# A change to a kernel

A Trainium2 kernel in Tile. Each change is traced through the code before it is run; then its result is given, and at the end why.

## The inputs

From the reference program:

~~~python
D_MODEL = 1024
BATCH = 1
SEQ = 256
DEPTH = 2
GRID_W = 64
CTX_LEN = 256
RWKV_HEADS = 8
RWKV_HEAD_DIM = 64
RWKV_WIDTH = RWKV_HEADS * RWKV_HEAD_DIM
DECAY_LORA = 64
AAA_LORA = 64
GN_EPS = 64e-5
NA_HEADS = 8
NA_HEAD_DIM = 64
NA_WIDTH = NA_HEADS * NA_HEAD_DIM
NA_WIN_R = 8
NA_WIN_C = 16
DIFF_HEADS = 4
DIFF_QK_DIM = 64
DIFF_V_DIM = 2 * DIFF_QK_DIM
DIFF_WIDTH = DIFF_HEADS * DIFF_V_DIM
Q_BLOCK = 128
ROPE_THETA = 10000.0
SUBLN_EPS = 1e-5
N_BRANCH = 3
BRANCH_WIDTH = 512
RMS_EPS = 1e-6
NEG_INF = -1e30
RWKV_SHIFT_WIDTH = 3 * RWKV_WIDTH + 2 * DECAY_LORA + 2 * AAA_LORA
DIFF_QKV_WIDTH = 2 * (DIFF_HEADS * 2 * DIFF_QK_DIM) + DIFF_WIDTH
IN_SIZES = (RWKV_SHIFT_WIDTH, RWKV_WIDTH,
            3 * NA_WIDTH, NA_WIDTH,
            DIFF_QKV_WIDTH, DIFF_WIDTH,
            N_BRANCH * D_MODEL)
D_IN = sum(IN_SIZES)
kernel_name = "hybrid_rwkv7_natten_diffattn_parallel_block"
_drawn_inputs = setup_inputs
def setup_inputs(seed: int = 0) -> dict:
    key = jax.random.key(seed)
    ks = jax.random.split(key, 26)
    f32 = jnp.float32
    D, L = D_MODEL, DEPTH
    nrm = lambda k, shape, s: jax.random.normal(k, shape, f32) * s
    return {
        "x": nrm(ks[0], (BATCH, SEQ, D), 1.0),
        "c": nrm(ks[1], (BATCH, D), 1.0),
        "ctx": nrm(ks[2], (BATCH, CTX_LEN, D), 1.0),
        "c_ctx": nrm(ks[3], (D,), 1.0),
        "w_mod": nrm(ks[4], (L, D, 3 * D), 0.5 * D ** -0.5),
        "b_mod": nrm(ks[5], (L, 3 * D), 0.02),
        "g_pre": 1.0 + nrm(ks[6], (L, D), 0.05),
        "g_post": 1.0 + nrm(ks[7], (L, D), 0.05),
        "w_in": nrm(ks[8], (L, D, D_IN), D ** -0.5),
        "shift_mu": jax.random.uniform(ks[9], (L, 2, RWKV_SHIFT_WIDTH), f32, 0.0, 0.5),
        "k_k": 0.85 + nrm(ks[10], (L, RWKV_WIDTH), 0.05),
        "k_a": 1.0 + nrm(ks[11], (L, RWKV_WIDTH), 0.05),
        "r_k": nrm(ks[12], (L, RWKV_HEADS, RWKV_HEAD_DIM), 0.1),
        "w0": jax.random.uniform(ks[13], (L, 2, RWKV_WIDTH), f32, -6.0, -1.0),
        "w_up": nrm(ks[14], (L, 2, DECAY_LORA, RWKV_WIDTH), 0.1),
        "a0": nrm(ks[15], (L, 2, RWKV_WIDTH), 0.1),
        "a_up": nrm(ks[16], (L, 2, AAA_LORA, RWKV_WIDTH), 0.5 * AAA_LORA ** -0.5),
        "ln_x_g": 1.0 + nrm(ks[17], (L, RWKV_WIDTH), 0.05),
        "ln_x_b": nrm(ks[18], (L, RWKV_WIDTH), 0.02),
        "rpb": nrm(ks[19], (L, NA_HEADS, 2 * NA_WIN_R - 1, 2 * NA_WIN_C - 1), 0.1),
        "lam_q": nrm(ks[20], (L, 2, DIFF_QK_DIM), 0.1),
        "lam_k": nrm(ks[21], (L, 2, DIFF_QK_DIM), 0.1),
        "diff_subln": 1.0 + nrm(ks[22], (L, DIFF_V_DIM), 0.05),
        "w_branch": nrm(ks[23], (L, N_BRANCH, BRANCH_WIDTH, D), BRANCH_WIDTH ** -0.5),
        "w_out": nrm(ks[24], (L, D, D), D ** -0.5),
    }
def setup_inputs(seed=0):
    import zlib
    import numpy as np
    out = dict(_drawn_inputs(seed))
    spreads = {}
    factors = {'g_post': 2.711,
     'a0': 4.408,
     'ln_x_g': 3.565,
     'ln_x_b': 8.0,
     'rpb': 41.576,
     'lam_k': 4.978,
     'diff_subln': 5.38}
    for name, (base, spread) in spreads.items():
        noise = np.random.default_rng([zlib.crc32(name.encode()), seed]).standard_normal(out[name].shape)
        drawn = base * np.exp(spread * noise) if base else spread * noise
        out[name] = __import__('jax').numpy.asarray(drawn.astype(out[name].dtype))
    for name, factor in factors.items():
        out[name] = (out[name] * factor).astype(out[name].dtype)
    return out
~~~

## The kernel

This version passes the check below. Parts that the changes do not touch are left out, as marked.

~~~python
import math
from contextlib import ExitStack
import numpy as np
import concourse.bass as bass
import concourse.tile as tile
from concourse import mybir
from concourse._compat import with_exitstack
F32 = mybir.dt.float32
F32R = mybir.dt.float32r
I32 = mybir.dt.int32
AF = mybir.ActivationFunctionType
ALU = mybir.AluOpType
AX = mybir.AxisListType
PSUM = bass.MemoryType.PSUM
DRAM = bass.MemoryType.DRAM
L = 2
NX = 256
T = 512
GN_EPS = 64e-5
SUBLN_EPS = 1e-5
RMS_EPS = 1e-6
NEG = -1e30
DECAY = math.exp(-0.5)
PCOL = {}
# ... lines 25 to 29 left out
NPC = _n
CCOL = {}
# ... lines 32 to 36 left out
NCC = _n
def _constants():
    p = np.arange(128)
    c = np.zeros((128, NCC), np.float32)
    def put(name, a):
        c[:, CCOL[name][0]:CCOL[name][1]] = a
# ... lines 43 to 49 left out
    tok = np.arange(NX)
    inv = np.float32(10000.0) ** (-np.arange(0, 32, 2, dtype=np.float32) / np.float32(32))
    ar = (tok // 64).astype(np.float32)[:, None] * inv
    ac = (tok % 64).astype(np.float32)[:, None] * inv
    ang = np.concatenate([ar, ar, ac, ac], -1).T
    rot = np.zeros((128, 128), np.float32)
# ... lines 56 to 62 left out
    cs = np.concatenate([np.tile(np.cos(ang), (2, 1)), np.tile(np.sin(ang), (2, 1))], 1)
    return c, cs
def _layout(x, c, ctx, c_ctx, w_mod, b_mod, g_pre, g_post, w_in, shift_mu, k_k, k_a, r_k,
            w0, w_up, a0, a_up, ln_x_g, ln_x_b, rpb, lam_q, lam_k, diff_subln, w_branch, w_out):
    A = np.asarray
    out = {}
    out["xt"] = np.concatenate([A(x)[0], A(ctx)[0]], 0)
    out["cv"] = np.stack([A(c)[0], A(c_ctx)], -1).reshape(8, 128, 2).transpose(1, 0, 2)
    def chunks(w, kc, nc_):
        l, r, cc = w.shape
        return w.reshape(l, r // (128 * kc), kc, 128, cc // nc_, nc_).transpose(0, 4, 1, 3, 2, 5)
# ... lines 74 to 76 left out
    out["wg"] = wm[:, :, :, 2].reshape(L, 8, 128, 2, 2, 256).transpose(0, 1, 3, 2, 4, 5)
    out["wi"] = chunks(A(w_in), 2, 256)
    wb = A(w_branch).reshape(L, 3, 2, 2, 128, 4, 256).transpose(0, 1, 5, 2, 4, 3, 6)
    out["wb"] = wb
    out["wo"] = chunks(A(w_out), 2, 256)
    def col(a):
        a = A(a).reshape(L, -1)
        return a.reshape(L, -1, 128).transpose(0, 2, 1)
# ... lines 85 to 90 left out
    b2 = np.broadcast_to(b2, (L, 2, 2, 32, 4, 128)).reshape(L, 128, 512)
    wide = lambda a: np.broadcast_to(a.reshape(L, 4, 1, 256), (L, 4, 32, 256)).reshape(L, 128, 256)
    out["rows"] = np.concatenate([b2, wide(bm[:, 2]), wide(A(g_post))], 2)
    out["lam"] = np.broadcast_to(
        np.concatenate([A(lam_q).reshape(L, 1, 128), A(lam_k).reshape(L, 1, 128)], 2), (L, 128, 256))
    twice = lambda w: np.concatenate([A(w).reshape(L, 2, 64, 2, 256).transpose(0, 3, 2, 1, 4)] * 2, 2)
    out["wup"], out["aup"] = twice(w_up), twice(a_up)
    ci = np.arange(64)
    cs = np.clip(ci - 8, 0, 48)
    ok = (ci[None] >= cs[:, None]) & (ci[None] < cs[:, None] + 16)
    ri = np.arange(4)
    dr = ri[None] - ri[:, None] + 7
    dc = np.clip(ci[None] - ci[:, None], -15, 15) + 15
    g = A(rpb)[:, :, dr[:, None, :, None], dc[None, :, None, :]]
    g = np.where(ok[None, None, None, :, None, :], g, np.float32(NEG))
    out["nb"] = g.reshape(L, 4, 2, 2, 128, 256).transpose(0, 3, 1, 4, 2, 5)
    out["cst"], out["cos"] = _constants()
    return {k: np.ascontiguousarray(v, dtype=np.float32) for k, v in out.items()}
NSLOT = 52
class K:
    def __init__(self, tc, io, out):
        self.tc, self.nc, self.io, self.out = tc, tc.nc, io, out
        self.n = 0
        self.have = {}
        self.in_order = False
        self.yl = [dict(inv=(59.8, 32.75), qq=(6, 9.66), step=(6, 6), na=(2.5, 1.19), diff=(0.8, 2.9),
                        A=(0, 0), B=(0, 4), G=(0, 0), C=(5.6, 7.2)),
                   dict(inv=(25.5, 54), qq=(6, 6.9), step=(6, 6), na=(0, 2.3), diff=(4.72, 8.12),
                        A=(0, 0), B=(0, 0), G=(0, 0), C=(8, 8))]
    def count(self):
        self.n += 1
        return self.n
    def slot(self, shape=(128, 512), dt=F32):
        self.n += 1
        return self.slab.tile(list(shape), dt, tag="k", name=f"k{self.n}")
    def small(self, w, dt=F32):
        self.n += 1
        return self.smp.tile([128, w], dt, tag=f"s{w}", bufs={1: 16, 8: 8}.get(w, 5), name=f"s{self.n}")
    def ps(self, tag, shape=(128, 512)):
        self.n += 1
        return self.psp.tile(list(shape), F32, tag=tag, bufs=self.psb.get(tag, 2), name=f"{tag}{self.n}")
    def act(self, out, in_, func=AF.Copy, **kw):
        return self.nc.scalar.activation(out=out, in_=in_, func=func, **kw)
    def dma(self, eng, out, in_):
        return eng.dma_start(out=out, in_=in_)
    def mset(self, eng, ap, v):
        return eng.memset(ap, v)
    def rcp(self, out, in_):
        return self.nc.vector.reciprocal(out=out, in_=in_)
    def cp(self, out, in_):
        return self.nc.vector.tensor_copy(out, in_)
    def red(self, out, in_, op, **kw):
        return self.nc.vector.tensor_reduce(out=out, in_=in_, axis=AX.X, op=op, **kw)
    def vtr(self, out, in_):
        return self.nc.vector.transpose(out=out, in_=in_)
    def tt(self, out, a, b, op, eng=None):
        return (eng or self.nc.vector).tensor_tensor(out=out, in0=a, in1=b, op=op)
    def ts(self, out, a, s1, s2=None, op0=ALU.mult, op1=None, eng=None):
        kw = dict(op1=op1) if op1 is not None else {}
        return (eng or self.nc.vector).tensor_scalar(out=out, in0=a, scalar1=s1, scalar2=s2, op0=op0, **kw)
    def stt(self, out, a, s, b, op0, op1):
        return self.nc.vector.scalar_tensor_tensor(out=out, in0=a, scalar=s, in1=b, op0=op0, op1=op1)
    def mm(self, out, lhsT, rhs, start=True, stop=True):
        return self.nc.tensor.matmul(out, lhsT=lhsT, rhs=rhs, start=start, stop=stop)
    def tr(self, out, in_):
        k = in_.shape[0]
        return self.nc.tensor.transpose(out, in_, self.ident[0:k, 0:k])
    def rsqrt(self, v, n, scale, eps, op=ALU.add, rows=128):
        a, b, y, t = (self.small(n) for _ in range(4))
        self.ts(a, v, scale, eps, ALU.mult, op)
        self.ts(y.bitcast(I32), a.bitcast(I32), -0.5, float(0x5F3759DF), ALU.mult, ALU.add)
        self.ts(b, a, -0.5 * 0.375 ** 3)
        self.tt(t, y, y, ALU.mult)
        self.tt(t, t, a, ALU.mult)
        self.stt(t, t, -10.0 / 3.0, t, ALU.add, ALU.mult)
        self.stt(y, t, 5.0, y, ALU.add, ALU.mult)
        self.tt(t, y, y, ALU.mult)
        self.tt(t, t, b, ALU.mult)
        self.stt(y, t, 1.5 * 0.375, y, ALU.add, ALU.mult)
        return y
    def chunk(self, ap, slab=False):
        self.n += 1
        w = self.slot() if slab else self.wr.tile([128, 512], F32, tag="wr", name=f"wr{self.n}")
        ins = self.dma(self.nc.sync, w, ap.rearrange("p a b -> p (a b)"))
        if self.in_order:
            self.tc.keep_in_program_order(ins)
        return w
    def split(self, ap):
        w = self.chunk(ap)
        h = self.wh.tile([128, 512], F32R, tag="wh", name=f"wh{self.n}")
        lo = self.wl.tile([128, 512], F32R, tag="wl", name=f"wl{self.n}")
        self.act(h, w)
        self.tt(lo, w, h.bitcast(F32), ALU.subtract)
        return (h.rearrange("p (a b) -> p a b", a=2), lo.rearrange("p (a b) -> p a b", a=2))
    def split_act(self, src, dhi, dlo, scale=None):
        if scale is None:
            self.act(dhi, src)
            self.tt(dlo, src, dhi.bitcast(F32), ALU.subtract)
        else:
            self.act(dhi, src, scale=scale)
            self.stt(dlo, src, scale, dhi.bitcast(F32), ALU.mult, ALU.subtract)
    def mm3(self, out, lh, rh, start, stop):
        self.mm(out, lh[0], rh[0], start, False)
        self.mm(out, lh[0], rh[1], False, False)
        self.mm(out, lh[1], rh[0], False, stop)
    def z_part(self, w, kh, p, j, c0, n):
        for k in range(2):
            kk = 2 * kh + k
            self.mm3(p[j], [a[:, k, 128 * j:128 * j + 128] for a in w],
                     [h[kk][:, c0:c0 + n] for h in self.h], kk == 0, kk == 7)
    def skewed(self, l, c, part, us):
        w = []
        for kh in range(4):
            w.append(self.split(self.io["wi"][l, c, kh]))
            part(w[kh], kh, 0)
            if kh:
                part(w[kh - 1], kh - 1, 1)
            if kh < 3:
                yield us
        part(w[3], 3, 1)
    def z_pair(self, l, c, c0, n):
        p = [self.ps("z", (128, n)) for _ in range(2)]
        yield from self.skewed(l, c, lambda w, kh, j: self.z_part(w, kh, p, j, c0, n), n * 0.0051)
        return p
    def z_tok(self, l, c, dst, off):
        p = [self.ps("z", (128, 2, 256)) for _ in range(2)]
        def part(w, kh, j):
            for t in range(2):
                for k in range(2):
                    kk = 2 * kh + k
                    c0 = 256 * j + 128 * t
                    self.mm3(p[j][:, t, :], [h[kk][:, c0:c0 + 128] for h in self.h],
                             [a[:, k, :] for a in w], kk == 0 and t == 0, kk == 7 and t == 1)
        yield from self.skewed(l, c, part, 2.6)
        for t in range(2):
            o = self.gs.tile([128, 2, 256], F32, tag="gs", name=f"gs{self.count()}_{t}")
            self.act(o, p[t])
            self.dma(self.nc.sync, dst[:, 2 * t:2 * t + 2, off:off + 256], o)
        yield 2.6
    def z_feat(self, l, c, n, dst, scale=1.0):
        p = yield from self.z_pair(l, c, 0, n)
        ts, store = self.stages(n)
        for j in range(2):
            self.act(ts[j], p[j], scale=scale)
        store(dst[:, :, :n])
        yield n * 0.0102
    def params(self, l):
        pc = self.par.tile([128, NPC], F32, tag="pc", bufs=2, name=f"pc{l}")
        self.dma(self.nc.gpsimd, pc, self.io["pc"][l])
        P = {k: pc[:, a:b] for k, (a, b) in PCOL.items()}
        P["dv"] = self.par.tile([128, 64], F32, tag="dv", bufs=2, name=f"dv{l}")
        return P
    def derived(self, l, P):
        d = P["dv"]
        late = self.tc.keep_in_program_order
        P["mu1"] = d[:, 0:14]
        late(self.tt(P["mu1"], P["mup"], P["mun"], ALU.add))
        late(self.ts(P["mu1"], P["mu1"], -1.0, 1.0, ALU.mult, ALU.add))
        P["kkh"] = d[:, 14:18]
        late(self.ts(P["kkh"], P["kk"], 0.5))
        P["ka2"] = d[:, 18:22]
        late(self.ts(P["ka2"], P["ka"], 0.5))
        P["ka1"] = d[:, 22:26]
        late(self.ts(P["ka1"], P["ka"], -0.5, 1.0, ALU.mult, ALU.add))
        P["a0h"] = d[:, 26:34]
        late(self.ts(P["a0h"], P["a0"], 0.5))
        P["w0h"] = d[:, 39:47]
        late(self.ts(P["w0h"], P["w0"], 0.5))
        li = 0.8 - 0.6 * math.exp(-0.3 * l)
        P["sub"] = d[:, 34:35]
        late(self.ts(P["sub"], P["subln"], 1.0 - li))
        lam = self.stage(256)
        self.dma(self.nc.gpsimd, lam, self.io["lam"][l])
        pr = lam[:, 0:128].rearrange("p (a b) -> p a b", a=2)
        late(self.tt(pr, pr, lam[:, 128:256].rearrange("p (a b) -> p a b", a=2), ALU.mult))
        e = d[:, 36:38]
        late(self.red(e, pr, ALU.add))
        self.act(e, e, AF.Exp)
        P["nlam"] = d[:, 38:39]
        late(self.tt(P["nlam"], d[:, 37:38], d[:, 36:37], ALU.subtract))
        late(self.ts(P["nlam"], P["nlam"], -li, None, ALU.add))
    def cvec(self):
        c = self.const.tile([128, 8, 2], F32, tag="cv", name="cv")
        th = self.const.tile([128, 8, 2], F32, tag="cvt", name="cvt")
        self.cs = self.const.tile([128, 8, 16, 2], F32, tag="cs", name="cs")
        self.dma(self.nc.sync, c, self.io["cv"])
        self.act(th, c, AF.Tanh, scale=0.5)
        self.stt(th, th, 1.0, c, ALU.add, ALU.mult)
        self.ts(self.cs, th.rearrange("p k (o s) -> p k o s", o=1).to_broadcast([128, 8, 16, 2]), 0.5)
    def mod_load(self, l, ws, n):
        for i in range(len(ws), min(n, 32)):
            ws.append(self.chunk(self.io["wm"][l, i // 8, i % 8], True))
    def mod_rows(self, l, P, ws):
        rows = self.slot()
        self.dma(self.nc.gpsimd, rows, self.io["rows"][l, :, 0:512])
        mp = self.ps("y", (128, 4, 128))
        A = self.par.tile([128, 2, 4, 2], F32, tag="mA", bufs=2, name=f"mA{l}")
        B = self.par.tile([128, 2, 4, 2], F32, tag="mB", bufs=2, name=f"mB{l}")
        gp = P["gpre"].rearrange("p (g q) -> p g q", q=2)
        P["A"], P["B"] = A.rearrange("p s g q -> p s (g q)"), B.rearrange("p s g q -> p s (g q)")
        for g in range(4):
            for k in range(8):
                for i in range(4):
                    ins = self.mm(mp[32 * i:32 * i + 32, g, :], self.cs[:, k].rearrange("p a b -> p (a b)"),
                                  ws[8 * g + k][:, 128 * i:128 * i + 128], k == 0, k == 7)
                    if l and g == k == i == 0:
                        self.tc.keep_in_program_order(ins)
                yield 0.3
            row = rows[:, 128 * g:128 * g + 128]
            self.tt(row, mp[:, g], row, ALU.add)
            tq = self.ps("z", (128, 2, 2, 32))
            self.tr(tq.rearrange("p a b c -> p (a b c)"), row)
            for s in range(2):
                self.stt(A[:, s, g], tq[:, 1, :, s], 1.0, gp[:, g], ALU.add, ALU.mult)
                self.act(B[:, s, g], tq[:, 0, :, s])
            self.have["mod", l, g] = True
            yield 0
    def mod_gate(self, l, P):
        mp = self.ps("y", (128, 256))
        for k in range(8):
            ws = [self.chunk(self.io["wg"][l, k, i]) for i in range(2)]
            for g in range(4):
                self.mm(mp[32 * g:32 * g + 32, :], self.cs[:, k].rearrange("p a b -> p (a b)"),
                        ws[g // 2][:, 256 * (g % 2):256 * (g % 2) + 256], k == 0, k == 7)
            yield 0.5
        row = self.stage(512)
        self.dma(self.nc.gpsimd, row, self.io["rows"][l, :, 512:1024])
        gt = self.par.tile([128, 256], F32, tag="gt", bufs=2, name=f"gt{l}")
        self.tt(gt, mp, row[:, 0:256], ALU.add)
        self.tt(gt, gt, row[:, 256:512], ALU.mult)
        for s in range(2):
            self.dma(self.nc.sync, self.td[l][:, s, :], gt[s:128:32, :])
    def gate_rows(self, l, s):
        G = [self.slot((128, 2, 256)) for _ in range(2)]
        for half in range(2):
            self.dma(self.nc.gpsimd, G[half],
                     self.td[l][2 * half:2 * half + 2, s, :].partition_broadcast(128))
        return [g.rearrange("p a b -> p (a b)") for g in G]
    def norm_rows(self, xs, inplace=False):
        ss = self.small(4)
        for t in range(2):
            for j in range(2):
                junk = self.stage(512)
                self.act(junk, xs[t][j], AF.Square, accum_out=ss[:, 2 * t + j:2 * t + j + 1])
        s2 = self.small(2)
        self.red(s2, ss.rearrange("p (t j) -> p t j", j=2), ALU.add)
        rs = self.rsqrt(s2, 2, 1.0 / 1024, RMS_EPS)
        hn = []
        for t in range(2):
            r = []
            for j in range(2):
                o = xs[t][j] if inplace else self.slot()
                if j == 0:
                    self.act(o, xs[t][j], AF.Copy, scale=rs[:, t:t + 1])
                else:
                    self.ts(o, xs[t][j], rs[:, t:t + 1])
                r.append(o)
            hn.append(r)
        return hn
    def turn_rows(self, hn, k, p):
        for t, h in enumerate(hn):
            ins = self.tr(p[:, 128 * t:128 * t + 128], h[k // 4][:, 128 * (k % 4):128 * (k % 4) + 128])
            if self.in_order and t == k == 0:
                self.tc.keep_in_program_order(ins)
    def h_new(self):
        self.h = ([self.slot(dt=F32R) for _ in range(8)], [self.slot(dt=F32R) for _ in range(8)])
    def start(self, l, P, xs, mod, ws, nr=T):
        self.in_order = l == 0
        self.mod_load(l, ws, 16)
        hn = self.norm_rows(xs[0:2], True) + self.norm_rows(xs[2:4], True)
        ht = []
        for _ in range(8 if l == 0 else 0):
            next(mod)
        for k in range(8):
            p = self.ps("b")
            self.turn_rows(hn, k, p)
            ht.append(self.slot())
            self.act(ht[k], p)
        self.h_new()
        chunks = (6, 2, 4)
        p = {}
        for g in range(5):
            while g < 4 and ("mod", l, g) not in self.have:
                next(mod, None)
            for i, c in enumerate(chunks if g else ()):
                if g == 1:
                    p[c] = [self.ps("zab"[i]) for _ in range(2)]
                w = self.split(self.io["wi"][l, c, g - 1])
                for j in range(2):
                    self.z_part(w, g - 1, p[c], j, 0, T)
            if g:
                self.mod_load(l, ws, 8 * g + 16)
            for k in (2 * g, 2 * g + 1) if g < 4 else ():
                for s in range(2):
                    c = slice(256 * s, 256 * s + 256)
                    self.ts(ht[k][:, c], ht[k][:, c], P["A"][:, s, k:k + 1], P["B"][:, s, k:k + 1], ALU.mult, ALU.add)
                self.split_act(ht[k], self.h[0][k], self.h[1][k])
        self.in_order = False
        self.now(mod)
        self.derived(l, P)
        self.rwkv_wa(l, P, p[6], 0, T)
        row = [self.rwkv_rows(l, P, 0, w, p[c], 0, T, True) for w, c in ((0, 2), (2, 4))]
        r = self.now(self.z_pair(l, 0, 0, nr))
        self.have["rx", l, 0] = True
        self.have["rz", l, 0] = row[0], self.rwkv_rows(l, P, 0, 1, r, 0, nr, nr == T) or [None, None], row[1]
    def stage(self, n):
        return self.gs.tile([128, n], F32, tag="gs", name=f"gs{self.count()}")
    def stages(self, n):
        if n <= 256:
            t = self.gs.tile([128, 2, n], F32, tag="gs", name=f"gs{self.count()}")
            return [t[:, 0, :], t[:, 1, :]], lambda dst: self.dma(self.nc.sync, dst, t)
        ts = [self.stage(n), self.stage(n)]
        def store(dst):
            for j in range(2):
                self.dma(self.nc.sync, dst[:, j, :], ts[j])
        return ts, store
    def pair_load(self, src, n, q=None):
        if n <= 256:
            t = self.slot((128, 2, n))
            self.dma(q or self.nc.gpsimd, t, src)
            return [t[:, 0, :], t[:, 1, :]]
        ts = [self.slot((128, n)) for _ in range(2)]
        for j in range(2):
            self.dma(q or self.nc.gpsimd, ts[j], src[:, j, :])
        return ts
    def shift(self, P, ps, j, n, o=None):
        if o is None:
            o = self.slot((128, n))
        self.act(o, ps, AF.Copy, scale=P["mu1"][:, j:j + 1])
        o3, p3 = (a.rearrange("p (s t) -> p s t", t=256) for a in (o, ps))
        self.stt(o3[:, :, 1:], p3[:, :, :-1], P["mup"][:, j:j + 1], o3[:, :, 1:], ALU.mult, ALU.add)
        self.stt(o3[:, :, :-1], p3[:, :, 1:], P["mun"][:, j:j + 1], o3[:, :, :-1], ALU.mult, ALU.add)
        return o
    def rwkv_wa(self, l, P, p, c0, n):
        wl, la = self.shift(P, p[0], 12, n), self.shift(P, p[1], 13, n)
        for s in range(c0 // 256, (c0 + n) // 256):
            c = slice(256 * s - c0, 256 * s - c0 + 256)
            t = self.slot((128, 256))
            self.act(t, wl[:, c], AF.Tanh)
            self.have["wa", l, s] = self.stacked(t), self.stacked(la[:, c])
    def stacked(self, x):
        o = self.slot((128, 2, 256), F32R)
        for d in range(2):
            h, w = slice(64 * d, 64 * d + 64), slice(64 - 64 * d, 128 - 64 * d)
            self.act(o[h, d], x[h])
            self.tt(o[w, d], x[h], o[h, d].bitcast(F32), ALU.subtract)
        return o
    def twin(self, ap):
        h, lo = self.slot((128, 2, 256), F32R), self.slot((128, 2, 256), F32R)
        w = self.wr.tile([128, 2, 256], F32, tag="wr", name=f"wr{self.count()}")
        self.dma(self.nc.gpsimd, w, ap)
        self.act(h, w)
        self.tt(lo, w, h.bitcast(F32), ALU.subtract, self.nc.gpsimd)
        return h, lo
    def lora(self, p, w, x, d, j):
        c = slice(128 * j, 128 * j + 128)
        self.mm(p, w[0][:, d, c], x[:, d], True, False)
        self.mm(p, w[1][:, d, c], x[:, d], False, True)
    def rwkv_rows(self, l, P, g, w, p, c0, n, keep=False):
        tile_ = lambda j: 2 * (2, 0, 4)[w] + 2 * g + j
        dst = self.rd[l][g][:, :, w, :]
        if not keep:
            ts, store = self.stages(n)
            for j in range(2):
                self.shift(P, p[j], tile_(j), n, ts[j])
            store(dst[:, :, c0:c0 + n])
            return None
        row = []
        for j in range(2):
            o = self.shift(P, p[j], tile_(j), n)
            if n > 256:
                self.dma(self.nc.gpsimd, dst[:, j, c0:c0 + n - 256], o[:, 0:n - 256])
            row.append(o[:, n - 256:n])
        return row
    def rwkv_z(self, l, P, g, c0, n, nr, keep=False):
        r = []
        for w, (c, m) in enumerate(((2 + g, n), (g, nr), (4 + g, n))):
            if m == 0:
                r.append([None, None])
                continue
            p = yield from self.z_pair(l, c, c0, m)
# ... lines 472 to 477 left out
    def rwkv(self, l, P, last):
        nq = NX if last else T
        H = None
        for sg in range(2):
            H = yield from self.rwkv_seg(l, P, sg, sg == 1 or not last, H)
    def rwkv_seg(self, l, P, sg, wy, H):
# ... lines 484 to 487 left out
        e["PC"] = self.par.tile([128, 4, 8], F32, tag="PC", bufs=2, name=f"PC{self.n}")
        e["UV"] = [self.k4.tile([128, 2, 8, 64], F32, tag="k4", name=f"UV{self.n}_{n}") for n in range(4)]
        e["Lab"] = self.inv.tile([128, 32, 64], F32, tag="Lab", name=f"Lab{self.n}")
# ... lines 491 to 497 left out
        H, Y = yield from self.rwkv_steps(e, H)
# ... lines 499 to 504 left out
        nc, l, P, sg = self.nc, e["l"], e["P"], e["sg"]
        rows = self.need("rx" if sg else "rz", l, g)
# ... lines 507 to 544 left out
        nc, P, j, G = self.nc, e["P"], i % 2, e["G"][i // 2]
# ... lines 546 to 560 left out
        self.act(kd, th, AF.Identity, scale=P["ka2"][:, i:i + 1], bias=P["ka1"][:, i:i + 1])
# ... lines 562 to 565 left out
    def pair_scaled(self, e, i):
        nc, P, wy, j, G, p = self.nc, e["P"], e["wy"], i % 2, e["G"][i // 2], e["pair"][i]
        La, th, kd, kkh, rS = p["La"], p["b"], p["k"], G["kkh"][:, j, :], G["r"][j]
        self.n += 1
        Pi = self.pi.tile([128, 2, 4, 65], F32, tag="pi", name=f"pi{self.n}")
# ... lines 571 to 575 left out
        self.act(Pv, La, AF.Exp, scale=0.5 * DECAY)
# ... lines 577 to 582 left out
        AR = self.k4.tile([128, 2, 4, 128], F32, tag="k4", name=f"ar{self.n}")
        BK = self.k4.tile([128, 2, 4, 128], F32, tag="k4", name=f"bk{self.n}")
# ... lines 585 to 594 left out
    def pair_scores(self, e, i):
        P, wy, W, j, G = e["P"], e["wy"], e["W"], i % 2, e["G"][i // 2]
# ... lines 597 to 622 left out
        if wy:
            RS = self.slot((128, 2, 4, 64))
# ... lines 625 to 637 left out
    def rwkv_inv(self, e):
        nc, Lab = self.nc, e["Lab"]
        rows = lambda d, q: slice(64 * d + 32 * q, 64 * d + 32 * q + 32)
        self.n += 1
        inv = lambda: self.inv.tile([128, 32, 32], F32, tag="X", bufs=3, name=f"X{self.count()}")
        X = inv()
# ... lines 644 to 653 left out
        for s in range(1, 31):
            m = 31 - s
            tmp = self.inv.tile([128, m, s], F32, tag="tmp", bufs=2, name=f"tmp{self.n}_{s}")
# ... lines 657 to 660 left out
        RA, RB = inv(), inv()
# ... lines 662 to 666 left out
        for hf in range(2):
            QQ = self.ps("a", (128, 16, 32))
            for k in range(16):
                for d in range(2):
                    rs, ra, cs = off(d)
                    N = RB if d == 0 else RA
# ... lines 673 to 677 left out
        for d in range(2):
            R = RA if d == 0 else RB
# ... lines 680 to 683 left out
        for hf in range(2):
            EE = self.ps("a", (128, 16, 32))
            for k in range(16):
                for d in range(2):
                    rs, ra, cs = off(d)
                    R = RA if d == 0 else RB
# ... lines 690 to 694 left out
    def rwkv_steps(self, e, H):
        wy, sg, Lab, UV, PC, S = e["wy"], e["sg"], e["Lab"], e["UV"], e["PC"], e["S"]
        half = lambda d: slice(64 * d, 64 * d + 64)
        Y = [self.slot((128, 8, 64)) for _ in range(2)] if wy else None
# ... lines 699 to 701 left out
        for n in range(4):
# ... lines 703 to 716 left out
            zs = self.k4.tile([128, 8, 64], F32, tag="k4", name=f"zs{self.n}_{n}")
# ... lines 718 to 725 left out
            if not (sg == 1 and n == 3):
# ... lines 727 to 730 left out
                Hn = self.st.tile([128, 8, 64], F32, tag="H", bufs=2, name=f"H{self.n}_{n}")
                pcb = PC[:, n].rearrange("p (h o) -> p h o", o=1).to_broadcast([128, 8, 64])
                src = hps
                if not first:
                    src = self.k4.tile([128, 8, 64], F32, tag="k4", name=f"ht{self.n}_{n}")
# ... lines 736 to 752 left out
            H = Hn
# ... lines 754 to 786 left out
    def rwkv_out(self, l, nq):
        return [o for g in range(2) for o in self.pair_load(self.od[l][g][:, :, :nq], nq)]
    def gate_load(self, l, b, g, c0, n, j=None):
        self.need("gate", l, 2 * b + g)
        shape = [128, 2, n] if j is None else [128, n]
        t = self.gl.tile(shape, F32, tag="gl", name=f"gl{self.count()}")
        src = self.gd[l][2 * b + g][:, :, c0:c0 + n]
        self.dma(self.nc.gpsimd, t, src if j is None else src[:, j, :])
        return t
    def gates(self, l, n, b):
        for g in range(2):
            p = yield from self.z_pair(l, (7, 15, 23)[b] + g, 0, n)
            ts, store = self.stages(n)
            for j in range(2):
                self.act(ts[j], p[j], AF.Tanh, scale=0.5)
                self.stt(ts[j], ts[j], 1.0, p[j], ALU.add, ALU.mult)
            store(self.gd[l][2 * b + g][:, :, :n])
            self.have["gate", l, 2 * b + g] = True
            yield n * 0.0102
    def mgates(self, l, n, b):
        for g in range(4):
            p = yield from self.z_pair(l, 25 + 4 * b + g, 0, n)
            ts, store = self.stages(n)
            for j in range(2):
                self.act(ts[j], p[j], AF.Tanh, scale=0.5)
            store(self.md[l][4 * b + g][:, :, :n])
            self.have["mgate", l, 4 * b + g] = True
            yield n * 0.0102
    def softmax(self, s, nk):
        m = self.small(1)
        self.red(m, s, ALU.max, negate=True)
        p, den = self.slot((128, nk)), self.small(1)
        self.act(p, s, AF.Exp, bias=m, accum_out=den)
        rd = self.small(1)
        self.rcp(rd, den)
        return p, rd, den
    def attn_z(self, l, w, nq):
        c = (9, 17)[w]
        for jj in range(2):
            yield from self.z_feat(l, c + jj, nq, self.qd[l][w][jj], 0.125)
            yield from self.z_feat(l, c + 2 + jj, T, self.kd[l][w][jj])
        for jj in range(2):
            yield from self.z_tok(l, c + 4 + jj, self.vd[l][w], 256 * jj)
        self.have["attn", l, w] = True
    def twice(self, src, n):
        t = self.k4.tile([128, 2, n], F32, tag="k4", name=f"tw{self.count()}")
        src = src.rearrange("(h p) t -> p h t", h=2)
        for m in range(2):
            self.dma(self.nc.sync, t[64 * m:64 * m + 64], src)
        return [t[:, 0, :], t[:, 1, :]]
    def qk_stack(self, i, q, k, nq, doubled):
# ... lines 838 to 856 left out
        def scores(out, c, k0):
            self.mm(out, a[:, c], b[:, k0:], True, False)
            self.mm(out, lo[:, c], b[:, k0:], False, True)
        return scores
    def pipe(self, units):
        n = max(len(u[0]) for u in units)
        for i in range(len(units) + n - 1):
            for s in range(n):
                if 0 <= i - s < len(units) and s < len(units[i - s][0]):
                    units[i - s][0][s]()
            yield units[min(i, len(units) - 1)][1]
    def attn(self, l, P, last):
        a = self.na(l, last)
        first, b = self.diff(l, P, last)
        n = len(a)
        for i, u in enumerate(first):
            f = a[n // 2 + 4 * i][0][0]
            a[n // 2 + 4 * i][0][0] = lambda f=f, u=u: (f(), u())
        yield from self.pipe(a + b)
    def na(self, l, last):
# ... lines 877 to 880 left out
        def pair(i):
            src = lambda d: d[l][0][i // 2][:, i % 2, :]
            q, k = self.twice(src(self.qd)[:, :nq], nq), self.twice(src(self.kd), T)
            s2.append([self.qk_stack(h, q[h], k[h], nq, True) for h in range(2)])
        pair(0)
        for g in range(2):
            t = self.k4.tile([128, 2, T], F32, tag="k4", name=f"at{self.count()}")
# ... lines 888 to 907 left out
        def turn(i, hp, qt):
            p = pr.pop((i, hp, qt))
            nt = 4 if qt < 2 else 2
            pt = self.ps("b", (128, nt, 128))
            for t in range(nt):
                self.tr(pt[:, t], p[:, 128 * t:128 * t + 128])
            for hf in range(nt // 2):
                key = i, hp, hf if qt < 2 else 2
                if qt % 2 == 0:
                    PT[key] = self.slot((128, 2, 256))
                self.act(PT[key][:, :, 128 * (qt % 2):128 * (qt % 2) + 128], pt[:, 2 * hf:2 * hf + 2])
# ... lines 919 to 937 left out
        units = [(i, hp, qt) for i in range(4) for qs in ((0, 1), (2, 3))[:1 if last else 2]
                 for hp in range(2) for qt in qs]
        return [([lambda f=f, u=u: f(*u) for f in (scores, turn, values)], self.yl[l]["na"][u[2] // 2])
                for u in units]
    def rope(self, x, cs):
        x = x[:, 0:256]
        rp = self.ps("b", (128, 256))
        self.mm(rp, self.rot, x)
        t = self.slot((128, 256))
        self.tt(t, rp, cs[:, 1, :], ALU.mult)
        self.tt(x, x, cs[:, 0, :], ALU.mult)
        self.tt(x, x, t, ALU.add)
    def diff(self, l, P, last):
# ... lines 951 to 953 left out
        raw, sc, v, cos = {}, {}, [], []
        O, op, pm, wt = {}, {}, {}, {}
        og, gts = [None] * 4, {}
        def load(g):
            self.need("attn", l, 1)
            if g == 0:
                cs = self.slot((128, 2, 256))
                self.dma(nc.gpsimd, cs, self.io["cos"].rearrange("p (a b) -> p a b", a=2))
                cos.append(cs)
            q = self.pair_load(self.qd[l][1][g][:, :, :nq], nq, nc.sync)
            k = self.pair_load(self.kd[l][1][g], T, nc.sync)
            for j in range(2):
                raw[2 * g + j] = q[j], k[j]
            if g == 0:
                for t in range(2):
                    v.extend(self.pair_load(self.vd[l][1][:, 2 * t:2 * t + 2, :], T, nc.sync))
        def turned(h):
            q, k = raw.pop(h)
            self.rope(q, cos[0])
            self.rope(k, cos[0])
            sc[h] = [self.qk_stack(m, q, k, nq, False) for m in range(2)]
        keys = lambda qt: (4, 0) if qt < 2 else (2, 256)
        def scores(qt, h, m):
            nk, k0 = keys(qt)
            s = self.ps("a", (128, 128 * nk))
            sc[h][m](s, slice(128 * qt, 128 * qt + 128), k0)
            pm[qt, h, m] = self.softmax(s, 128 * nk)
        def combine(qt, h):
            (p0, _, d0), (p1, r1, _) = pm[qt, h, 0], pm[qt, h, 1]
            c = self.small(1)
            self.stt(c, r1, P["nlam"], d0, ALU.mult, ALU.mult)
            self.stt(p0, p1, c, p0, ALU.mult, ALU.add)
        def first(qt, h):
            scores(qt, h, 0)
            scores(qt, h, 1)
            combine(qt, h)
            if qt == 0 and h == 0:
                load(1)
            if qt == 1 and h < 3:
                turned(h + 1)
        def turn(qt, h):
            nk, k0 = keys(qt)
            p0 = pm[qt, h, 0][0]
            pt = self.ps("b", (128, nk, 128))
            for t in range(nk):
                self.tr(pt[:, t], p0[:, 128 * t:128 * t + 128])
            wt[qt, h] = self.slot((128, nk, 128))
            self.act(wt[qt, h], pt)
        def values(qt, h):
            nk, k0 = keys(qt)
            if qt == 0:
                op[h] = self.ps("y", (128, nqt, 128))
                O[h] = self.slot((128, nqt, 128))
            for t in range(nk):
                self.mm(op[h][:, qt, :], wt[qt, h][:, t], v[t + k0 // 128][:, 128 * h:128 * h + 128],
                        t == 0, t == nk - 1)
            self.act(O[h][:, qt], op[h][:, qt], scale=pm[qt, h, 0][1])
        def norm(g):
            ss = self.small(2 * nqt)
            for j in range(2):
                sq = self.slot((128, nqt, 128))
                self.act(sq, O[2 * g + j], AF.Square)
                self.red(ss[:, nqt * j:nqt * j + nqt], sq, ALU.add)
            gts[g] = [self.gate_load(l, 2, g, 256 * s, 256) for s in range(nqt // 2)]
            rs = self.rsqrt(ss, 2 * nqt, 1.0 / 128, SUBLN_EPS).rearrange("p (a b o) -> p a b o", a=2, o=1)
            for j in range(2):
                self.tt(O[2 * g + j], O[2 * g + j], rs[:, j].to_broadcast([128, nqt, 128]), ALU.mult)
        def close(g):
            for h in (2 * g, 2 * g + 1):
                og[h] = self.slot((128, nq))
                for s in range(nqt // 2):
                    p = self.ps("b", (128, 256))
                    for t in range(2):
                        self.tr(p[:, 128 * t:128 * t + 128], O[h][:, 2 * s + t])
                    self.stt(og[h][:, 256 * s:256 * s + 256], p, P["sub"], gts[g][s][:, h % 2], ALU.mult, ALU.mult)
            if g:
                self.have["og", l, 2] = og
        nop = lambda: None
        units = []
        for h in range(4):
            for qt in range(nqt):
                units.append(([lambda f=f, u=(qt, h): f(*u) for f in (first, turn, values)],
                              self.yl[l]["diff"][qt // 2]))
            if h % 2:
                units.append(([nop, nop, nop, lambda g=h // 2: norm(g), lambda g=h // 2: close(g)], 0))
        return (lambda: load(0), lambda: turned(0)), units
    def merge(self, l, b, acc, nq):
        while ("og", l, b) not in self.have:
            yield None
        og = []
        for o in self.have["og", l, b] if b else self.rwkv_out(l, nq):
            og.append((self.slot((128, nq), F32R), self.slot((128, nq), F32R)))
            self.split_act(o, *og[-1])
        ths = []
        for c in range(4):
            w = [self.split(self.io["wb"][l, b, c, kh]) for kh in range(2)]
            for a in range(len(ths), min(c + 2, 4)):
                self.need("mgate", l, 4 * b + a)
                ths.append(self.pair_load(self.md[l][4 * b + a][:, :, :nq], nq))
            for j in range(2):
                dt = 2 * c + j
                th = ths[c][j]
                p = self.ps("zab"[dt % 3] if b == 2 else "z", (128, nq))
                for k in range(4):
                    self.mm3(p, [a[:, k % 2, 128 * j:128 * j + 128] for a in w[k // 2]], og[k], k == 0, k == 3)
                if acc[dt] is None:
                    acc[dt] = self.slot((128, nq))
                    self.stt(acc[dt], th, 1.0, p, ALU.add, ALU.mult)
                else:
                    self.stt(th, th, 1.0, p, ALU.add, ALU.mult)
                    self.tt(acc[dt], acc[dt], th, ALU.add, self.nc.gpsimd)
            yield nq * 0.0102
    def merged(self, acc, nq):
        s = []
        for k in range(8):
            hl = (self.slot((128, nq), F32R), self.slot((128, nq), F32R))
            self.split_act(acc[k], *hl, scale=0.25)
            s.append(hl)
        return s
    def outproj(self, l, s, ns, ss, ahead):
        G = [self.gate_rows(l, st) for st in range(ns)]
        y = []
        for t in range(2 * ns):
            yt = self.k4.tile([128, 2, 512], F32, tag="k4", name=f"y{self.count()}")
            y.append([yt[:, 0, :], yt[:, 1, :]])
        for c in range(4):
            p = [self.ps("za"[c % 2], (128, 2, 256)) for _ in range(ns)]
            for kh in range(4):
                w = self.split(self.io["wo"][l, c, kh])
                ahead(4 * c + kh)
                for t in range(2 * ns):
                    for k in range(2):
                        kk = 2 * kh + k
                        self.mm3(p[t // 2][:, t % 2, :], [a[:, 128 * t:128 * t + 128] for a in s[kk]],
                                 [a[:, k, :] for a in w], kk == 0 and t % 2 == 0, kk == 7 and t % 2 == 1)
            cs = slice(256 * (c % 2), 256 * (c % 2) + 256)
            for t in range(2 * ns):
                pt = p[t // 2][:, t % 2, :]
                self.act(self.stage(256), pt, AF.Square, accum_out=ss[:, 4 * t + c:4 * t + c + 1])
                self.tt(y[t][c // 2][:, cs], pt, G[t // 2][c // 2][:, cs], ALU.mult)
        return y
    def rows_load(self, src, t, xs):
        xs.append([self.slot(), self.slot()])
        for j in range(2):
            self.dma(self.nc.sync, xs[t][j], src[128 * t:128 * t + 128, 512 * j:512 * j + 512])
    def residual(self, y, ss, xs, last):
        n = len(y)
        s2 = self.small(n)
        self.red(s2, ss.rearrange("p (t j) -> p t j", j=4), ALU.add)
        rs = self.rsqrt(s2, n, 1.0 / 1024, RMS_EPS)
        for t in range(n):
            for j in range(2):
                rows = slice(128 * t, 128 * t + 128)
                xo = xs[t][j]
                self.stt(xo, y[t][j], rs[:, t:t + 1], xo, ALU.mult, ALU.add)
                if last:
                    self.dma(self.nc.sync, self.out[rows, 512 * j:512 * j + 512], xo)
                elif t < 2:
                    self.dma(self.nc.gpsimd, self.xd[rows, 512 * j:512 * j + 512], xo)
    def run(self):
        tc, nc, io = self.tc, self.nc, self.io
        with ExitStack() as es:
            pool = lambda name, bufs, **kw: es.enter_context(tc.tile_pool(name=name, bufs=bufs, **kw))
# ... lines 1117 to 1122 left out
            self.pi = pool("pi", 1)
            self.inv = pool("inv", 1)
            self.st = pool("st", 1)
            self.gs, self.gl = pool("gs", 2), pool("gl", 2)
# ... lines 1127 to 1129 left out
            dt_ = lambda n, shape: dr.tile(list(shape), F32, tag=n, name=n)
            pairs = lambda n, l, m: [dt_(f"{n}{l}_{i}", (128, 2, T)) for i in range(m)]
            self.gd = [pairs("gd", l, 6) for l in range(L)]
            self.md = [pairs("md", l, 12) for l in range(L)]
# ... lines 1134 to 1139 left out
            self.xd = dr.tile([NX, 1024], F32, tag="xd", name="xd")
            self.cvec()
            xs = []
            for t in range(4):
                o = self.k4.tile([128, 2, 512], F32, tag="k4", name=f"x{t}")
                self.dma(self.nc.sync, o, io["xt"][128 * t:128 * t + 128].rearrange("p (a b) -> p a b", a=2))
                xs.append([o[:, 0, :], o[:, 1, :]])
            cst = self.const.tile([128, NCC], F32, tag="cst", name="cst")
            self.dma(nc.gpsimd, cst, io["cst"])
            for k, (a, b) in CCOL.items():
                setattr(self, k, cst[:, a:b])
            P = self.params(0)
            ws = []
            self.start(0, P, xs, self.mod_rows(0, P, ws), ws)
            for l in range(L):
                last = l == L - 1
                nq = NX if last else T
                acc = [None] * 8
                PN = None if last else self.params(l + 1)
                def mods():
                    if l == 0:
                        yield from self.mod_gate(l, P)
                    if not last:
                        yield from self.mod_gate(l + 1, PN)
                def zs():
# ... lines 1165 to 1177 left out
                fill = self.chain(self.both(mods(), zs()), self.merge(l, 0, acc, nq), self.merge(l, 1, acc, nq))
                self.weave(self.rwkv(l, P, last), fill, False)
                self.weave(self.attn(l, P, last), fill)
                self.now(self.merge(l, 2, acc, nq))
                s = self.merged(acc, nq)
                xsrc = io["xt"] if l == 0 else self.xd
                ws, xs = [], []
                if not last:
                    mod = self.mod_rows(l + 1, PN, ws)
                def ahead(i):
                    if i % 4 == 3 and i // 4 < (2 if last else 4):
                        self.rows_load(xsrc, i // 4, xs)
                    if not last and i >= 4:
                        self.mod_load(l + 1, ws, i)
                ss = self.small(8 if last else 16)
                y = self.outproj(l, s, 1 if last else 2, ss, ahead)
                if not last:
                    next(mod)
                self.residual(y, ss, xs, last)
                if not last:
                    self.start(l + 1, PN, xs, mod, ws, NX)
                P = PN
    def chain(self, *gens):
        for g in gens:
            yield from g
    def both(self, *gens):
        gens = list(gens)
        while gens:
            for g in list(gens):
                try:
                    yield next(g)
                except StopIteration:
                    gens.remove(g)
    def now(self, gen):
        try:
            while True:
                next(gen)
        except StopIteration as e:
            return e.value
    def need(self, *key):
        while key not in self.have:
            if next(self.fill) is None:
                raise RuntimeError(f"nothing provides {key}")
        return self.have[key]
    def weave(self, main, fill, drain=True):
        self.fill = fill
        debt = 0.0
        while True:
            try:
                w = next(main)
            except StopIteration:
                break
            debt += w
            while debt > 0:
                f = next(fill, None)
                if f is None:
                    break
                debt -= f
# ... lines 1236 to 1238 left out
def kernel(**inputs):
    import concourse.bacc as _bacc
    from concourse.bass_utils import run_bass_kernel_spmd as _run
    arrays = _layout(**inputs)
    nc = _bacc.Bacc("TRN2", target_bir_lowering=False, num_devices=1)
    io = {k: nc.dram_tensor(f"in_{k}", v.shape, F32, kind="ExternalInput").ap() for k, v in arrays.items()}
    out = nc.dram_tensor("out_x", (NX, 1024), F32, kind="ExternalOutput").ap()
    with tile.TileContext(nc) as tc:
        K(tc, io, out).run()
    r = _run(nc, [{f"in_{k}": v for k, v in arrays.items()}], core_ids=[0])
    return r.results[0]["out_x"].reshape(1, NX, 1024)
~~~

## The check

Each version is built for the chip and then run in the instruction-level simulator with its race detector on. The run must end, and the outputs must be finite and agree with the reference within bounds. A version can fail by a data race, a semaphore race, a deadlock, NaN or inf, wrong values, a read of memory that it has not written, or a refusal by the build. The simulator fills memory that was never written with NaN and refuses most reads of bytes that still belong to an earlier tile. Tile gives a tile its slot at its first write; tiles of one tag take their slots in the order in which the code first writes them, while other ready work may be reordered; a deadlock over slots is found when the kernel is built.

## Change 1, to the kernel above

~~~diff
--- before.py
+++ after.py
@@ -113,9 +113,9 @@
         self.n = 0
         self.have = {}
         self.in_order = False
-        self.yl = [dict(inv=(59.8, 32.75), qq=(6, 9.66), step=(6, 6), na=(2.5, 1.19), diff=(0.8, 2.9),
+        self.yl = [dict(inv=(59.8, 32.75), qq=(6, 9.66), step=(6, 6), na=(2.5, 1.19), diff=(0.8, 2.9), nd=(2, 5),
                         A=(0, 0), B=(0, 4), G=(0, 0), C=(5.6, 7.2)),
-                   dict(inv=(25.5, 54), qq=(6, 6.9), step=(6, 6), na=(0, 2.3), diff=(4.72, 8.12),
+                   dict(inv=(25.5, 54), qq=(6, 6.9), step=(6, 6), na=(1.0, 2.3), diff=(3, 8.12), nd=(0, 2),
                         A=(0, 0), B=(0, 0), G=(0, 0), C=(8, 8))]
     def count(self):
         self.n += 1
@@ -175,8 +175,8 @@
         if self.in_order:
             self.tc.keep_in_program_order(ins)
         return w
-    def split(self, ap):
-        w = self.chunk(ap)
+    def split(self, ap, w=None):
+        w = self.chunk(ap) if w is None else w
         h = self.wh.tile([128, 512], F32R, tag="wh", name=f"wh{self.n}")
         lo = self.wl.tile([128, 512], F32R, tag="wl", name=f"wl{self.n}")
         self.act(h, w)
@@ -282,7 +282,10 @@
             ws.append(self.chunk(self.io["wm"][l, i // 8, i % 8], True))
     def mod_rows(self, l, P, ws):
         rows = self.slot()
-        self.dma(self.nc.gpsimd, rows, self.io["rows"][l, :, 0:512])
+        ins = self.dma(self.nc.sync, rows, self.io["rows"][l, :, 0:512])
+        if self.in_order:
+            self.tc.keep_in_program_order(ins)
+        yield 0
         mp = self.ps("y", (128, 4, 128))
         A = self.par.tile([128, 2, 4, 2], F32, tag="mA", bufs=2, name=f"mA{l}")
         B = self.par.tile([128, 2, 4, 2], F32, tag="mB", bufs=2, name=f"mB{l}")
@@ -352,39 +355,47 @@
             ins = self.tr(p[:, 128 * t:128 * t + 128], h[k // 4][:, 128 * (k % 4):128 * (k % 4) + 128])
             if self.in_order and t == k == 0:
                 self.tc.keep_in_program_order(ins)
+    def h_feat(self, P, hn, k):
+        p = self.ps("b")
+        self.turn_rows(hn, k, p)
+        t = self.slot()
+        for s in range(2):
+            c = slice(256 * s, 256 * s + 256)
+            A, B = P["A"][:, s, k:k + 1], P["B"][:, s, k:k + 1]
+            self.ts(t[:, c], p[:, c], A, B, ALU.mult, ALU.add)
+            self.act(self.h[0][k][:, c], p[:, c], AF.Identity, scale=A, bias=B)
+        self.tt(self.h[1][k], t, self.h[0][k].bitcast(F32), ALU.subtract)
     def h_new(self):
         self.h = ([self.slot(dt=F32R) for _ in range(8)], [self.slot(dt=F32R) for _ in range(8)])
     def start(self, l, P, xs, mod, ws, nr=T):
         self.in_order = l == 0
-        self.mod_load(l, ws, 16)
+        chunks = (6, 2, 4)
+        raw = {}
+        def load(g):
+            self.mod_load(l, ws, 8 * g + 8)
+            for c in chunks if l == 0 and g < 4 else ():
+                raw[c, g] = self.chunk(self.io["wi"][l, c, g])
+        if l == 0:
+            next(mod)
+        load(0)
+        load(1)
         hn = self.norm_rows(xs[0:2], True) + self.norm_rows(xs[2:4], True)
-        ht = []
-        for _ in range(8 if l == 0 else 0):
-            next(mod)
-        for k in range(8):
-            p = self.ps("b")
-            self.turn_rows(hn, k, p)
-            ht.append(self.slot())
-            self.act(ht[k], p)
         self.h_new()
-        chunks = (6, 2, 4)
         p = {}
         for g in range(5):
-            while g < 4 and ("mod", l, g) not in self.have:
-                next(mod, None)
+            if g < 4:
+                while ("mod", l, g) not in self.have:
+                    next(mod, None)
+                for k in (2 * g, 2 * g + 1):
+                    self.h_feat(P, hn, k)
             for i, c in enumerate(chunks if g else ()):
                 if g == 1:
                     p[c] = [self.ps("zab"[i]) for _ in range(2)]
-                w = self.split(self.io["wi"][l, c, g - 1])
+                w = self.split(self.io["wi"][l, c, g - 1], raw.get((c, g - 1)))
                 for j in range(2):
                     self.z_part(w, g - 1, p[c], j, 0, T)
             if g:
-                self.mod_load(l, ws, 8 * g + 16)
-            for k in (2 * g, 2 * g + 1) if g < 4 else ():
-                for s in range(2):
-                    c = slice(256 * s, 256 * s + 256)
-                    self.ts(ht[k][:, c], ht[k][:, c], P["A"][:, s, k:k + 1], P["B"][:, s, k:k + 1], ALU.mult, ALU.add)
-                self.split_act(ht[k], self.h[0][k], self.h[1][k])
+                load(g + 1)
         self.in_order = False
         self.now(mod)
         self.derived(l, P)
@@ -1035,7 +1046,7 @@
                 units.append(([lambda f=f, u=(qt, h): f(*u) for f in (first, turn, values)],
                               self.yl[l]["diff"][qt // 2]))
             if h % 2:
-                units.append(([nop, nop, nop, lambda g=h // 2: norm(g), lambda g=h // 2: close(g)], 0))
+                units.append(([nop, nop, nop, lambda g=h // 2: norm(g), lambda g=h // 2: close(g)], self.yl[l]["nd"][h // 2]))
         return (lambda: load(0), lambda: turned(0)), units
     def merge(self, l, b, acc, nq):
         while ("og", l, b) not in self.have:
@@ -1193,6 +1204,7 @@
                 y = self.outproj(l, s, 1 if last else 2, ss, ahead)
                 if not last:
                     next(mod)
+                    next(mod)
                 self.residual(y, ss, xs, last)
                 if not last:
                     self.start(l + 1, PN, xs, mod, ws, NX)
~~~

### Trace

1. The diff, in its order.
- `yl`: new key `nd`, changed `na` and `diff` weights. Numbers only.
- `split(ap, w=None)`: may take a ready tile of tag "wr".
- `mod_rows`: the `rows` DMA moves from gpsimd to sync, kept in order when `in_order`, followed by a new `yield 0`.
- `h_feat`: new. Takes a PSUM tile of tag "b", a slot `t`, and writes `h[0][k]` and `h[1][k]`.
- `start`: `raw` chunks are loaded ahead (tag "wr"). `ht` is gone. The transposes move from before the g loop into it.
- `diff` units: the weight 0 becomes `nd[h // 2]`.
- `run`: a second `next(mod)`.

2. Weights. `nd=(2, 5)` and `(0, 2)` are indexed by `h // 2` for h = 1, 3, giving 0 and 1. `pipe` yields them to `weave` as debt, so they only change where fill work is interleaved. `fill` returning None breaks the loop. Closed by `if f is None: break`.

3. The `mod_rows` generator. Layer 0: `next(mod)` stops after the rows DMA, before any use of `ws`. Then `load(0)` and `load(1)` give 16 wm chunks. Group 0 reads `ws[0..7]` and group 1 reads `ws[8..15]`. `load(2)` at the end of g=1 gives 24, and `load(3)` gives 32. Group 3 reads `ws[24..31]`. Layer 1: the first next does the DMA, the second allocates `mp` and reads `ws[0]`, which exists because `ahead(15)` loaded 15. Every index is filled before its read.

4. `raw` keys. `load(g)` for g = 0..3 stores `(c, g)`, and the splits at g = 1..4 ask for `(c, g-1)`, so 0..3. The last set, (c,3), is loaded at the end of g=2 and used at g=4. In layer 1 `raw.get` returns None and `chunk` is called. Six "wr" tiles are asked for before the first split in code. The depth of "wr" is in left-out lines of `run`. A split of chunk (6,0) needs only its own DMA and a wh/wl tile, so a fourth or later "wr" DMA waiting on that release makes no cycle by itself with the wm chunks 0..7 already ahead of it on sync. Nothing printed shows a fault here.

5. Operands of `h_feat`. `self.ts(t, p, A, B)` reads PSUM once with two F32 [128,1] scalars on the Vector engine, which is legal. `self.act(..., AF.Identity, scale=A, bias=B)` on the Scalar engine reads PSUM and writes F32R in SBUF; `kd` already uses `AF.Identity` with pointer operands. `self.tt(h[1][k], t, h[0][k])` has both inputs in SBUF. The scale and bias columns A and B for k = 2g, 2g+1 come from `A[:, s, g]`, written when `have["mod", l, g]` is set, before `h_feat`. Arithmetic: hi is the rounded affine value and lo is t minus hi. The two engines may round the affine differently, but lo takes up that difference.

6. Slots of tag "k", 52 of them. Layer 1 in `start` after `load(1)`: rows 1, ws 16, xs 8 = 25 once outproj's `s` and `G` are done. At g=0, +4 h and 2 temporaries = 31. At g=1, +4 h = 33 plus temporaries. Group 0's ws are then finished, so `load(2)` does not exceed 52. `xs[t][0]` is released after k=3. No slot cycle shows.

7. PSUM tags. Question: what holds "b" when `h_feat` runs at g=2? Run the loop.
- g=0: `h_feat` k=0, 1 takes b tiles 1, 2, each released after its two ts and two acts.
- g=1: `h_feat` k=2, 3 takes b tiles 3, 4, also released. Then `p[c] = [self.ps("zab"[i]) for _ in range(2)]` gives p[6] two "z", p[2] two "a", p[4] two "b". `z_part` with kh=0 writes all six with start at kk=0.
- g=2: `h_feat` k=4 calls `self.ps("b")`, a third tile while both p[4] tiles are accumulating.
- p[4] receives its stop at `kk == 7`, in `z_part` at g=4, and is read only afterwards by `rwkv_rows(..., p[c], ...)`.

In the old code all eight "b" transposes came before the g loop, so they preceded p[4] and each could be released.

8. How many banks has "b"? `self.psb` is in a left-out line, default 2, so it has to be bounded from printed code. A tile [128,512] F32 is 2 KiB, one bank, and smaller PSUM tiles are padded to one. The Trainium skill's PSUM page gives 8 banks per partition. The passing version needs:
- "z": p[6] holds two while mod group 2 takes `tq = self.ps("z", ...)` at g=2, and p[6] can only finish with h[4], which needs that tq. So at least 3.
- "a": p[2] holds two. At least 2.
- "b": p[4] holds two. At least 2.
- "y": `mp` is live across the groups. At least 1.

Sum 3+2+2+1 = 8. Every minimum is therefore exact, and "b" has 2. The diff changes no pool.

9. Can reordering save it? Tiles of one tag are first written in code order: p[4]'s tiles are first written by `z_part` at g=1, before the transpose of k=4. That transpose waits for a release of a p[4] tile (k=2, 3's tiles were reused by p[4]). The release waits for `z_part` kh=2, whose rhs is `h[4][:, c0:c0 + n]`. h[4] is written by `h_feat(P, hn, 4)` from that very PSUM tile. This is a closed cycle on every schedule, in layer 0 already.

10. Remaining places. "z" use by `tq` is unchanged. xs tiles of k4 in layer 0 are held until k=7, and no other k4 tile is first written before `start` ends. `self.in_order` keeps the first transpose after the TensorE instruction just before it in code, and the data of the sync loads do not depend on it.

11. Weighing. The cycle over tag "b" is certain from the bank count and is met while the schedule is being built, before any value could go wrong. The other places closed or rest on unseen depths. Forecast: the build finds a deadlock over slots at the "b" tile of k=4, g=2.

Verdict before the run: it deadlocks (chance of passing: 4 in 100).

### Result

The version deadlocked.

~~~text
DeadlockException: Deadlock detected!
Tile pi219_1195 (needed by I-1197, InstMemset from kernel.py::137) is waiting for a slot of tag 'pi' of pool 'pi' (bufs=1); all of that tag's slots are held by pi188_1041.
Tile b113_546 (needed by I-547, InstMatmult from kernel.py::157) is waiting for a slot of tag 'b' of pool 'psp' (bufs=2); all of that tag's slots are held by b91_467, b92_468.
If the tiles on a line above must be live at the same time, raise bufs= for their tag or give some of them another tag.
  line 1258, in kernel: with tile.TileContext(nc) as tc:
~~~

## Trying a fix

Steps 7 to 9 found it. The second line shows tag 'b', bufs=2, with b113_546 waiting behind b91_467 and b92_468, the p[4] pair; the 'pi' line is likely its downstream effect. `h_feat` must transpose into a bank that no open accumulation needs: the third "z".

~~~diff
--- before.py
+++ after.py
@@ -357,5 +357,5 @@
                 self.tc.keep_in_program_order(ins)
     def h_feat(self, P, hn, k):
-        p = self.ps("b")
+        p = self.ps("z")
         self.turn_rows(hn, k, p)
         t = self.slot()
~~~

Step 8 leaves three "z" banks: p[6] keeps two, and `tq` and the `h_feat` tiles take turns in the third. Each is released by reads that need only the modulation and SBUF slots, not p[6]. After the loop `rwkv_wa` frees p[6] before `z_pair` asks for two. PSUM totals stay the same. The remaining risk is an unseen depth of "wr" or "wh", though neither appears in the message, or a later race. Chance of passing: 81 in 100.

The patched version passed the check.

The run confirms that moving the `h_feat` transpose to "z" cures the fault for the check; the patched version was not run on a chip. The 'pi' wait went away with no edit to that pool. Apart from that tag, all of the change stays. What is given up is overlap: once `p[6]` holds two "z" banks, `tq` and each transpose take turns in the third.

## Why change 1 failed

The rule that decides the case is that a tile waits while every slot of its tag is held. If the release of each of those slots needs the waiting tile's own result, no order can build. The message prints the wait, the order of first writes within a tag comes from the check's description, and the need for the result comes from `z_part` reading `h[4]`. Before the change, all eight transposes preceded the g loop, so each gave back its "b" slot before `p[4]` was opened.

On a chip. The build stops while the instructions are being ordered, so no program exists and nothing reaches a chip.

The trace in hindsight. The forecast was right. Steps 7 to 9 decided it, and step 8 did not guess the left-out `psb`: its minima fill the 8 banks, and the message confirms bufs=2 for "b". The same minima gave "z" the third bank that the repair uses. Step 4 rested on the left-out "wr" depth. The patched version still asks for six "wr" tiles before the first split, and it passed, so that place holds.

To carry over. When a change moves the first write of a tile to a later place in the code, list the tiles of its tag that are still in use there, such as accumulators opened in one trip of a loop and closed in a later one. If they fill the tag's bufs and the release of every one of them needs the new tile's result, the slots form a cycle.
